# A change to a kernel

A Trainium2 kernel in raw Bass. Each change is traced through the code before it is run; then its result is given, and at the end why.

## The inputs

From the reference program:

~~~python
D_MODEL = 1024
BATCH = 1
SEQ = 256
DEPTH = 2
DEC_BATCH = 8
DEC_SEQ = 1
PAST_LEN = 256
PAGE_SIZE = 128
N_HEADS = 4
HEAD_DIM = 64
V_DIM = 2 * HEAD_DIM
QK_W = N_HEADS * 2 * HEAD_DIM
ATTN_W = N_HEADS * V_DIM
POOL_WINDOWS = (2, 4, 8, 16)
N_POOL_GROUPS = len(POOL_WINDOWS)
POOL_W = D_MODEL // 2
POOL_GROUP_W = POOL_W // N_POOL_GROUPS
POOL_BUF = max(POOL_WINDOWS) - 1
N_BRANCH = 2
IN_COLS = 2 * QK_W + ATTN_W + POOL_W + N_BRANCH * D_MODEL
N_BUCKETS = 32
MAX_DISTANCE = 128
D_FF = 2816
N_EXPERTS = 8
TOP_K = 2
D_EXPERT = 3584
N_DENSE = (DEPTH + 1) // 2
N_MOE = DEPTH // 2
Q_BLOCK = 128
EPS = 1e-6
kernel_name = "hybrid_diffattn_pool_gated_decoder_step"
F32 = jnp.float32
_drawn_inputs = setup_inputs
def setup_inputs(seed: int = 0) -> dict:
    key = jax.random.key(seed)
    ks = iter(jax.random.split(key, 40))
    def nrm(shape, scale):
        return jax.random.normal(next(ks), shape, F32) * scale
    n_pages = PAST_LEN // PAGE_SIZE
    n_used = DEC_BATCH * n_pages
    n_phys = n_used + max(1, n_used // 4)
    perm = jax.random.permutation(next(ks), n_phys)
    page_table = perm[:n_used].reshape(DEC_BATCH, n_pages).astype(jnp.int32)
    D = D_MODEL
    return {
        "x_prompt": nrm((BATCH, SEQ, D), 1.0),
        "x_sample": nrm((DEC_BATCH, DEC_SEQ, D), 1.0),
        "c_prompt": nrm((BATCH, D), 1.0),
        "c_sample": nrm((DEC_BATCH, D), 1.0),
        "cache_k": nrm((DEPTH, n_phys, PAGE_SIZE, N_HEADS, 2, HEAD_DIM), 1.0),
        "cache_v": nrm((DEPTH, n_phys, PAGE_SIZE, N_HEADS, V_DIM), 1.0),
        "state_pool": nrm((DEPTH, DEC_BATCH, POOL_BUF, POOL_W), 1.0),
        "page_table": page_table,
        "rel_bias": nrm((N_BUCKETS, N_HEADS), 0.5),
        "w_ada": nrm((DEPTH, D, 6 * D), 0.5 * D ** -0.5),
        "b_ada": nrm((DEPTH, 6 * D), 0.02),
        "g_mix": 1.0 + nrm((DEPTH, D), 0.02),
        "g_ffn": 1.0 + nrm((DEPTH, D), 0.02),
        "w_in": nrm((DEPTH, D, IN_COLS), D ** -0.5),
        "q_norm": 1.0 + nrm((DEPTH, 2, HEAD_DIM), 0.02),
        "k_norm": 1.0 + nrm((DEPTH, 2, HEAD_DIM), 0.02),
        "diff_lambda": nrm((DEPTH, 4, HEAD_DIM), 0.1),
        "subln": 1.0 + nrm((DEPTH, V_DIM), 0.02),
        "w_pool": nrm((DEPTH, N_POOL_GROUPS, POOL_GROUP_W, POOL_GROUP_W), POOL_GROUP_W ** -0.5),
        "pool_scale": 1.0 + nrm((DEPTH, POOL_W), 0.1),
        "w_branch": nrm((DEPTH, ATTN_W + POOL_W, D), (ATTN_W) ** -0.5),
        "w_out": nrm((DEPTH, D, D), D ** -0.5),
        "w_ff_gate": nrm((N_DENSE, D, D_FF), D ** -0.5),
        "w_ff_up": nrm((N_DENSE, D, D_FF), D ** -0.5),
        "w_ff_down": nrm((N_DENSE, D_FF, D), D_FF ** -0.5),
        "w_router": nrm((N_MOE, D, N_EXPERTS), D ** -0.5),
        "w_exp_gate": nrm((N_MOE, N_EXPERTS, D, D_EXPERT), D ** -0.5),
        "w_exp_up": nrm((N_MOE, N_EXPERTS, D, D_EXPERT), D ** -0.5),
        "w_exp_down": nrm((N_MOE, N_EXPERTS, D_EXPERT, D), D_EXPERT ** -0.5),
    }
def setup_inputs(seed=0):
    import zlib
    import numpy as np
    out = dict(_drawn_inputs(seed))
    spreads = {}
    factors = {'g_mix': 2.958,
     'g_ffn': 4.344,
     'q_norm': 7.171,
     'k_norm': 3.015,
     'diff_lambda': 2.977,
     'subln': 6.955}
    for name, (base, spread) in spreads.items():
        noise = np.random.default_rng([zlib.crc32(name.encode()), seed]).standard_normal(out[name].shape)
        drawn = base * np.exp(spread * noise) if base else spread * noise
        out[name] = __import__('jax').numpy.asarray(drawn.astype(out[name].dtype))
    for name, factor in factors.items():
        out[name] = (out[name] * factor).astype(out[name].dtype)
    return out
~~~

## The kernel

This version passes the check below. Parts that the changes do not touch are left out, as marked.

~~~python
from collections import namedtuple
from contextlib import ExitStack
import numpy as np
import concourse.bass as bass
from concourse import mybir
F32 = mybir.dt.float32
I32 = mybir.dt.int32
ALU = mybir.AluOpType
ACT = mybir.ActivationFunctionType
AX = mybir.AxisListType
P = 128
LAYERS = 2
D = 1024
DC = D // P
S = 256
NS = 8
T = S + NS
NC = 1 + NS
# ... lines 19 to 33 left out
E = 8
CAP = 96
BODY = 7
BODIES = FE // P // BODY
WIDE = BODY * P
SLICE = WIDE // 4
TILES = CAP // 32
TURNS = E * BODIES
# ... lines 42 to 61 left out
    half = BUCKETS // 2
# ... lines 63 to 65 left out
def constants():
    c = np.zeros((P, CW), np.float32)
    def put(name, a):
# ... lines 69 to 88 left out
    put("slot", np.tile(np.arange(CAP), (P, 1)))
    put("slot_col", np.arange(P).reshape(P, 1) % 32 + 32 * np.arange(TILES).reshape(1, TILES))
    put("first", np.tile(np.arange(8, 0, -1), (P, 1)))
# ... lines 92 to 94 left out
    put("fold", np.tile(np.eye(32)[:, 0:E], (4, 1)))
# ... lines 96 to 99 left out
    put("inv", np.tile(i.reshape(1, 64), (P, 1)))
# ... lines 101 to 103 left out
        self.engine, self.sem, self.n = engine, sem, 0
# ... lines 105 to 108 left out
def build(nc, A, O, const_in):
    ctx = ExitStack()
    with ctx:
# ... lines 112 to 115 left out
        bank = [ctx.enter_context(nc.psum_tensor(f"bank{i}", [P, 512], F32)) for i in range(8)]
# ... lines 117 to 121 left out
        mod = sb("mod", [P, 48, NC])
# ... lines 123 to 135 left out
        zeros = sb("zeros", [P, 256])
# ... lines 137 to 144 left out
        def layout(parts, at=0):
# ... lines 146 to 157 left out
        def const(name, rows=P):
            return cst[0:rows, CO[name][0]:CO[name][1]]
        ident, ones, halves, before = const("ident"), const("ones"), const("halves"), const("before")
        inv_count = const("inv").rearrange("p (g t) -> p g t", g=H)
        PRO = layout([("x_tok", [P, 2, D]), ("xs_tok", [NS, D]), ("c_tok", [NC, D]), ("c_act", [NC, D]),
# ... lines 163 to 165 left out
        ATT = layout([("q_raw", [P, H, T]), ("qz", [P, 2, H, S]), ("q_s", [P, H, NS]), ("kT", [P, H, T]),
                      ("vT", [P, H, T]), ("u_ext", [P, H, BUF + S]), ("u_s", [P, H, NS]), ("u_last", [P, H, 23]),
                      ("yT", [P, H, T]), ("gate", [P, GC, T]), ("v_tok", [P, 2, 512]), ("k_tok", [P, 2, 512]),
# ... lines 169 to 173 left out
        oT = ATT["q_raw"]
        q_wide = [ATT["gate"].rearrange("p a b -> p (a b)")[:, 8 * T:8 * T + 2048].rearrange("p (b n) -> p b n", b=4),
                  sq[:, :, :].rearrange("p a b -> p (a b)")[:, 0:2048].rearrange("p (b n) -> p b n", b=4)]
        o_sq = ATT["prob"].rearrange("p a b -> p (a b)")[:, 0:2 * T].rearrange("p (a b) -> p a b", a=2)
        scr_a = sq[:, :, :].rearrange("p a b -> p (a b)")[:, 0:4 * 271].rearrange("p (g t) -> p g t", g=4)
# ... lines 179 to 189 stand in the diff
        x_tok_s = flat["silu"][0:NS, 0:D]
        gate_tok = flat["act"][:, 0:D]
        gate_tok_s = flat["h_tok"][0:NS, 2 * D:3 * D]
        picked = [[v[:, i * D:(i + 1) * D] for i in range(2)] + [flat["h_tok"][0:NS, j * D:(j + 1) * D]]
                  for j, v in enumerate((hT_flat, sq_flat))]
# ... lines 195 to 200 stand in the diff
        def slot(s):
            if s < RING:
                return ring[:, s, :, :]
            return extra[:, s - RING, :].rearrange("p (c n) -> p c n", c=DC)
        def wide(s):
# ... lines 206 to 212 left out
        def pair_cols(s):
            return ring[:, s:s + 2, :, :].rearrange("p s c n -> p (s c n)").rearrange("p (c n) -> p c n", c=DC)
        def pair(s):
            return ring[:, s:s + 2, :, :].rearrange("p s c n -> p s (c n)")
        h_rows = nc.dram_tensor("h_rows", [E * T, D], F32, kind="Internal").ap()
# ... lines 218 to 224 stand in the diff
                 exp_out a_ready a_mm aT_out av_mm o_out raw_s_mm raw_s_out top_s_ready exp_s_out prob_s_ready a_s_mm
                 a_s_out o_s_out o_square o_sum_mm o_root o_ready d_ready pool_mm y_ready branch_out x_new silu_out
                 act_out y_mm y_added route_mm logits_out sel_ready rank_mm routed h_got_mm h_got_out put_y_mm
                 final_mm final_out stored dve_step kv_used v_turned eps_set h_scaled pb_mm pb_out w_pool_in pooled
                 exp_two v_out_u got_ready gu_used d_used gu_mm silu_e act_e turned y_out put_ready routing_mm
                 wide_out turn_mm turn_out all_up_mm all_act_raw all_y_mm all_added all_cmb_mm all_cmb h_put
                 h_in_ready y_stored y_kept y_got scaled gate_mm gate_tok_out out_stored""".split()
# ... lines 232 to 304 left out
        def experts(dve, step, f, act_t, silu, add_f, read_mod):
# ... lines 306 to 309 left out
            dve.tensor_copy(F["wt_wide"], bank[6][:, 0:T]).then_inc(s.logits_kept, 1)
# ... lines 311 to 324 left out
            step(dve.scalar_tensor_tensor(out=logit, in0=F["one"], scalar=-3.0e38, in1=logit, op0=ALU.mult, op1=ALU.add))
# ... lines 326 to 328 left out
            dve.tensor_tensor(F["sel"][:, 0:3, :], F["sel"][:, 0:3, :], valid.to_broadcast([P, 3, E]), ALU.mult).then_inc(s.sel_ready, 1)
# ... lines 330 to 368 left out
            step(dve.tensor_tensor(key, F["two"], at(1).to_broadcast([P, 3, E]), ALU.mult))
            dve.tensor_tensor(F["wt"], F["wt"], key, ALU.add).then_inc(s.wt_ready, 1)
            base = Step(dve, s.scaled)
# ... lines 372 to 378 left out
                    dve.scalar_tensor_tensor(out=F["put"][:, t, :], in0=bank[5][:, 0:T],
                                             scalar=const("slot_col")[:, t:t + 1], in1=F["wt_wide"],
                                             op0=ALU.is_equal, op1=ALU.mult).then_inc(s.put_ready, 1)
            def add_picked(i):
                rows = min(P, T - i * P)
                x = x_tok[:, i, :] if i < 2 else x_tok_s
                gate = gate_tok if i < 2 else gate_tok_s
                for j in range(2):
                    base(dve.scalar_tensor_tensor(out=picked[j][i], in0=picked[j][i], scalar=m[0:rows, i, j:j + 1], in1=gate,
                                                  op0=ALU.mult, op1=ALU.mult))
                    base(dve.tensor_tensor(x, x, picked[j][i], ALU.add))
            most = dve.value_load(most_i[0:1, 0:1], min_val=0, max_val=T)
            with dve.If(most < CAP + 1):
                for m_ in range(TURNS):
                    e, b = m_ // BODIES, m_ % BODIES
                    for t in range(TILES):
                        dve.wait_ge(s.silu_e, TILES * m_ + t + 1)
                        if m_:
                            dve.wait_ge(s.turned, TILES * (m_ - 1) + t + 1)
                        dve.tensor_tensor(F["act_tok"][:, t, :].rearrange("p (i n) -> p n i", i=BODY),
                                          bank[t][:, SLICE:2 * SLICE].rearrange("p (n i) -> p n i", i=BODY),
                                          F["silu_tok"][:, t, :].rearrange("p (n i) -> p n i", i=BODY),
                                          ALU.mult).then_inc(s.act_e, 1)
                    if m_ >= 2:
                        dve.wait_ge(s.d_used, BODY * (m_ - 1))
                    for t in range(TILES):
                        dve.wait_ge(s.act_e, TILES * m_ + t + 1)
                        dve.transpose(F["actT"][:, m_ % 2, t, :], F["act_tok"][:, t, :]).then_inc(s.turned, 1)
# ... lines 407 to 409 left out
                            dve.tensor_copy(dst, src[0:E, 0:T]).then_inc(s.turn_out, 1)
                    if b == 2 and e < E - 1:
                        read_rows(e + 1)
                    if e == E - 1:
                        if b == 1:
# ... lines 415 to 436 stand in the diff
                step(dve.memset(f, 0.0))
                for dst, src in ((F["rankT"], bank[7]), (F["wtT"], bank[5])):
                    dve.wait_ge(s.turn_mm, 1)
                    dve.tensor_copy(dst, src[0:E, 0:T]).then_inc(s.turn_out, 1)
                for e in range(E):
# ... lines 442 to 444 left out
                with dve.Fori(0, E) as e:
                    with dve.Fori(0, BODIES) as b:
                        n = e * BODIES + b
                        for c in range(BODY):
                            dve.wait_ge(s.silu_e, n * BODY + (c + 1))
                            if c < BODY - 1:
                                dve.wait_ge(s.all_up_mm, n * (BODY - 1) + (c + 1))
# ... lines 452 to 454 left out
                            dve.wait_ge(s.all_act_raw, n * BODY + (c + 1))
                            dve.tensor_tensor(act_t[:, c, :], act_t[:, c, :], all_cmb[:, bass.ds(e, 1), :].rearrange("p e n -> p (e n)"),
                                              ALU.mult).then_inc(s.act_e, 1)
                        for j in range(DC):
                            if j < DC - 1:
                                dve.wait_ge(s.all_y_mm, n * (DC - 1) + (j + 1))
                            else:
                                dve.wait_ge(s.d_used, n * BODY + BODY)
# ... lines 463 to 467 left out
                for i in range(3):
                    rows = min(P, T - i * P)
                    for half in range(2):
# ... lines 471 to 474 left out
                        elif i == 1:
                            r.then_inc(s.final_out, 2)
                        else:
                            r.then_inc(s.final_out, 2)
        @block.sync
        def _(sp):
            cached = []
            for n, (key, src) in enumerate(stream):
                if key[0] in PAIRED:
                    if key[2] % 2 == 0:
                        if n >= RING:
                            sp.wait_ge(s.pages_used, freed(n + 1 - RING))
                        sp.dma_start(pair_cols(n % RING), src).then_inc(page_in[n % RING], 16)
                    continue
                if n >= RING:
                    sp.wait_ge(s.pages_used, freed(n - RING))
                if key[0] != "v":
                    sp.dma_start(slot(n % RING), src).then_inc(page_in[n % RING], 16)
                    continue
                if not cached:
                    sp.wait_ge(s.inputs_in, INPUTS)
                    cached = [sp.value_load(table[0:1, i:i + 1], min_val=0, max_val=PHYS - 1) for i in range(NS * PAGES)]
                for j in range(PAGES):
                    sp.dma_start(wide(n % RING)[:, 512 * j:512 * j + 512],
                                 A["cache_v"][key[1]][bass.ds(cached[PAGES * key[2] + j], 1)].rearrange(
                                     "o p h e -> (o p) (h e)")).then_inc(page_in[n % RING], 16)
            def gate_up_pages(m):
                e, b = m // BODIES, m % BODIES
                for r in range(DC):
                    for half, w in ((0, A["w_exp_gate"]), (1, A["w_exp_up"])):
                        at = eslot[2 * r + half]
                        if m:
                            sp.wait_ge(s.gu_used, DC * (m - 1) + r + 1)
                        else:
                            sp.wait_ge(s.pages_used, STRAIGHT - RING + 2 * r + 2)
                        sp.dma_start(wide(at)[:, 0:WIDE],
                                     w[0, e, r * P:(r + 1) * P, b * WIDE:(b + 1) * WIDE]).then_inc(page_in[at], 16)
            def down_pages(m):
                e, b = m // BODIES, m % BODIES
                rows = A["w_exp_down"][0, e, b * WIDE:(b + 1) * WIDE, :].rearrange("(p i) d -> p (i d)", i=BODY)
                for i in range(0, BODY, 2):
                    n = min(2, BODY - i)
                    at = eslot[2 * DC + i]
                    if m:
                        sp.wait_ge(s.d_used, BODY * (m - 1) + i + n)
                    elif at < RING:
                        sp.wait_ge(s.pages_used, STRAIGHT - RING + 2 * DC + i + n)
                    else:
                        sp.wait_ge(s.x_new, 3 * DC)
                        sp.wait_ge(s.pooled, LAYERS)
                    sp.dma_start(run(at, n), rows[:, i * D:(i + n) * D]).then_inc(page_in[at], 16)
            for m in range(TURNS):
                gate_up_pages(m)
# ... lines 528 to 537 stand in the diff
        @block.gpsimd
        def _(pool):
            rows = PRO["vec_a"], PRO["vec_b"]
            for dst, src in (
                    (rows[0][0:96, :], A["b_ada"].rearrange("l (j p) -> (l j) p", p=P)),
# ... lines 543 to 548 left out
                pool.dma_start(dst, src).then_inc(s.vectors_in, 16)
            for dst, src in (
# ... lines 551 to 554 left out
                pool.dma_start(dst, src).then_inc(s.inputs_in, 16)
            pool.wait_ge(s.eps_set, 3)
            pool.dma_start(w_route[:, :, 0:E], A["w_router"][0].rearrange("(c p) e -> p c e", p=P)).then_inc(s.inputs_in, 16)
            pool.wait_ge(s.inputs_in, INPUTS)
            page = [pool.value_load(table[0:1, i:i + 1], min_val=0, max_val=PHYS - 1) for i in range(NS * PAGES)]
            stores = 0
            for l in range(LAYERS):
                for b in range(NS):
                    pool.dma_start(O[7][l, b:b + 1, 0:BUF - 1, :], A["state_pool"][l, b:b + 1, 1:BUF, :]).then_inc(s.stored, 16)
# ... lines 564 to 570 left out
            for l in range(LAYERS):
# ... lines 572 to 583 left out
                for i in range(NS * PAGES):
                    if i == KV_RING:
                        pool.wait_ge(s.ks_ready, l + 1)
                        pool.dma_start(q_rows[NS * l:NS * l + NS, :], ATT["qs_tok"]).then_inc(s.q_kept, 16)
                        pool.wait_ge(s.q_kept, 16 * (l + 1))
                        pool.dma_start(q_wide[0], q_rows[NS * l:NS * l + 4, :].partition_broadcast(P)).then_inc(s.q_low_in, 16)
                        pool.wait_ge(s.d_ready, l + 1)
                        pool.dma_start(q_wide[1], q_rows[NS * l + 4:NS * l + NS, :].partition_broadcast(P)).then_inc(s.q_high_in, 16)
# ... lines 592 to 608 left out
                if l == 0:
                    pool.wait_ge(s.eps_set, 3)
                    for e in range(E):
                        for rows in h_rows[e * T:e * T + CAP, :], y_rows[e * CAP:(e + 1) * CAP, :]:
                            pool.dma_start(rows.rearrange("r (a n) -> r a n", a=4),
                                           zeros[0:CAP, :].unsqueeze(1).broadcast_to([CAP, 4, 256])).then_inc(s.stored, 16)
                            stores += 1
            pool.wait_ge(s.routed, 2)
            pool.wait_ge(s.tok_out, 12)
            for i in range(3):
                rows = min(P, T - i * P)
                for j in range(2):
                    pool.indirect_dma_start(h_rows, bass.IndirectOffsetOnAxis(ap=row_of[0:rows, j, i:i + 1], axis=0),
                                            FFN["h_tok"][0:rows, i, :], None).then_inc(s.h_put, 16)
# ... lines 623 to 631 left out
        def _(act):
            act.dma_start(PRO["c_tok"][0:1, :], A["c_prompt"]).then_inc(s.c_in, 16)
            act.dma_start(PRO["c_tok"][1:NC, :], A["c_sample"]).then_inc(s.c_in, 16)
            act.dma_start(cst[:, 0:2 * P], const_in[:, 0:2 * P]).then_inc(s.c_in, 16)
            act.dma_start(PRO["x_tok"], A["x_prompt"][0].rearrange("(i p) d -> p i d", p=P)).then_inc(s.tokens_in, 16)
            act.dma_start(PRO["xs_tok"], A["x_sample"].rearrange("b t d -> (b t) d")).then_inc(s.tokens_in, 16)
            act.dma_start(cst[:, 2 * P:WHOLE], const_in[:, 2 * P:WHOLE]).then_inc(s.rest_in, 16)
            act.dma_start(cst[0:NS, WHOLE:CW], const_in[0:NS, WHOLE:CW]).then_inc(s.rest_in, 16)
            act.wait_ge(s.c_in, 16 * 3)
# ... lines 641 to 645 left out
            def norm(n):
# ... lines 647 to 659 left out
                if n == 2 * LAYERS - 1:
                    act.wait_ge(s.pooled, LAYERS)
                    for i in range(3):
                        rows = min(P, T - i * P)
                        x = x_tok[:, i, :] if i < 2 else x_tok_s
                        for half in range(2):
                            act.wait_ge(s.tok_mm, 2 * i + half + 1)
                            act.copy(x[:, 512 * half:512 * half + 512], bank[2 * i + half][0:rows, :]).then_inc(s.tok_out, 1)
# ... lines 668 to 671 left out
            for l in range(LAYERS):
# ... lines 673 to 706 left out
                def read_k(i):
# ... lines 708 to 710 left out
                    act.copy(ATT["k_tok"][:, i, :], bank[7 - i][:, :]).then_inc(s.k_out, 1)
                def read_a(h):
# ... lines 713 to 715 left out
                    act.copy(ATT["aT"][:, h % 2, :], bank[h % 2][:, 0:384]).then_inc(s.aT_out, 1)
# ... lines 717 to 720 left out
                for g in range(GC):
# ... lines 722 to 727 left out
                    act.wait_ge(s.pages_used, used_up("z", l, 16 + g))
                    if g == 8:
                        act.wait_ge(s.raw_ready, NS * l + 4)
                    act.activation(ATT["gate"][:, g, :], bank[2 + g % 2][:, 0:T], ACT.Tanh, scale=0.5).then_inc(s.gate_out, 1)
# ... lines 732 to 759 left out
                if l == 0:
                    touch(ACT.Silu)
                    k = 0
                    for n in FF_GROUPS:
                        for c in range(n):
                            act.wait_ge(s.pages_used, used_up("gate", 0, k))
                            if c == 0:
                                act.wait_ge(s.act_out, k) if k else act.wait_ge(s.pooled, 1)
                            act.activation(FFN["silu"][:, c, :], bank[c % 2][:, 0:T], ACT.Silu).then_inc(s.silu_out, 1)
                            k += 1
                else:
                    touch(ACT.Exp)
                    for half in range(2):
                        act.wait_ge(s.tok_mm, 6 + half + 1)
                        for i in range(3):
                            rows = min(P, T - i * P)
                            act.copy(FFN["h_tok"][0:rows, i, :].rearrange("p (g r n) -> p r g n", g=4, r=DC)[:, 4 * half:4 * half + 4, :, :],
                                     bank[2 * i + half][0:rows, :].rearrange("p (r g n) -> p r g n", r=4, g=4)).then_inc(s.tok_out, 1)
                    act.wait_ge(s.logits_out, 1)
                    act.activation(FFN["max"][:, :, 3:4], FFN["max"][:, :, 3:4], ACT.Exp).then_inc(s.exp_two, 1)
                    touch(ACT.Silu)
                    act.wait_ge(s.routed, 1)
                    def read_y(e):
                        act.wait_ge(s.d_used, BODY * BODIES * (e + 1))
                        if e:
                            act.wait_ge(s.y_stored, 64 * e)
                        act.copy(FFN["y"][:, 0:2, :], bank[3][:, :].rearrange("p (t n) -> p t n", t=2)).then_inc(s.y_out, 1)
                        act.copy(FFN["y"][:, 2, :], bank[4][:, 0:S]).then_inc(s.y_out, 1)
                    def store_y(e):
                        act.wait_ge(s.y_out, 2 * (e + 1))
                        for q in range(4):
                            act.dma_start(y_rows[e * CAP:(e + 1) * CAP, q * S:(q + 1) * S].rearrange("(t r) n -> r t n", t=TILES),
                                          FFN["y"][32 * q:32 * q + 32, :, :]).then_inc(s.y_stored, 16)
                    def load_h(e):
                        if e == 1:
                            act.wait_ge(s.h_put, 16 * 6)
                        else:
                            act.wait_ge(s.h_got_out, TILES * e)
                        for g in range(4):
                            act.dma_start(h_in[32 * g:32 * g + 32, :, :],
                                          h_rows[e * T:e * T + CAP, g * S:(g + 1) * S].rearrange("(t r) n -> r t n", t=TILES)
                                          ).then_inc(s.h_in_ready, 16)
                    most = act.value_load(most_i[0:1, 0:1], min_val=0, max_val=T)
                    with act.If(most < CAP + 1):
                        for m in range(TURNS):
                            e, b = m // BODIES, m % BODIES
                            for t in range(TILES):
                                if t < TILES - 1:
                                    act.wait_ge(s.gu_mm, (TILES - 1) * m + t + 1)
                                else:
                                    act.wait_ge(s.gu_used, DC * (m + 1))
                                act.activation(FFN["silu_tok"][:, t, :], bank[t][:, 0:SLICE], ACT.Silu).then_inc(s.silu_e, 1)
                            if b == 0 and e:
                                read_y(e - 1)
                                store_y(e - 1)
                            if b == 1 and e < E - 1:
                                load_h(e + 1)
                            if m == 1:
# ... lines 818 to 833 stand in the diff
                                act.wait_ge(s.gu_mm, n * BODY + (c + 1))
                                act.activation(FFN["silu"][:, c, :], bank[c % 2][:, 0:T], ACT.Silu).then_inc(s.silu_e, 1)
        @block.tensor
        def _(pe):
            used = [0]
# ... lines 839 to 847 left out
            def column(out, w, x, ready=None):
# ... lines 849 to 852 left out
                mm.then_inc(s.pages_used, 1)
            def modulation(l, n, b):
# ... lines 855 to 860 left out
                mm.then_inc(s.pages_used, 1)
            pe.wait_ge(s.c_in, 16 * 3)
# ... lines 863 to 869 left out
            pe.wait_ge(s.tokens_in, 16 * 2)
            for c in range(DC):
# ... lines 872 to 875 left out
                pe.transpose(bank[2 + c % 4][:, S:T], PRO["xs_tok"][:, c * P:(c + 1) * P], ident[0:NS, 0:NS]).then_inc(s.x_mm, 1)
            for n in range(4, 8):
                modulation(0, n, 0)
            pe.wait_ge(s.vectors_in, VECTORS)
            pe.transpose(bank[6][:, 0:112], PRO["vec_a"], ident[0:112, 0:112])
            pe.transpose(bank[6][:, 112:142], PRO["vec_b"], ident[0:30, 0:30]).then_inc(s.vec_mm, 1)
            def sums(n):
                if n % 2:
                    pe.wait_ge(s.sq_added, n // 2 + 1)
# ... lines 885 to 893 left out
            for n in range(8, 16):
                modulation(0, n, 0)
                if n in (13, 14):
                    if n == 13:
                        pe.wait_ge(s.inputs_in, INPUTS)
# ... lines 899 to 904 left out
            pe.wait_ge(s.rest_in, 16 * 2)
# ... lines 906 to 915 left out
            for l in range(LAYERS):
# ... lines 917 to 922 left out
                def z(i):
# ... lines 924 to 940 left out
                    mm.then_inc(s.pages_used, 1)
# ... lines 942 to 971 left out
                def values(b):
# ... lines 973 to 985 left out
                    mm.then_inc(s.pages_used, 1)
# ... lines 987 to 1080 left out
                for j in range(8):
# ... lines 1082 to 1086 left out
                    mm.then_inc(s.pages_used, 1)
                out_bank = (0, 1, 6)
                for j in range(8):
# ... lines 1090 to 1096 left out
                    mm.then_inc(s.pages_used, 1)
# ... lines 1098 to 1106 left out
                def full_down(n, k, adds):
                    downs = [page("down", l, k + c) for c in range(n)]
                    for j in range(DC):
                        if j >= 3 or adds:
                            pe.wait_ge(s.y_added, adds + max(j - 2, 0))
                        for c in range(n):
# ... lines 1113 to 1116 left out
                            if j == DC - 1:
                                mm.then_inc(s.pages_used, 1)
# ... lines 1119 to 1127 left out
            for i in range(3):
                rows = min(P, T - i * P)
                for half in range(2):
# ... lines 1131 to 1133 left out
                    t.then_inc(s.tok_mm, 1)
            def turn_h(c):
# ... lines 1136 to 1138 left out
                if c % 4 == 3:
                    tr.then_inc(s.tok_mm, 1)
# ... lines 1141 to 1147 left out
            pe.wait_ge(s.tok_out, 6)
# ... lines 1149 to 1155 left out
            pe.wait_ge(s.logits_kept, 1)
# ... lines 1157 to 1166 left out
            pe.matmul(bank[6][:, 320:320 + 4 * E], before, FFN["sel"][:, :, :].rearrange("p i e -> p (i e)"), start=True, stop=False,
                      skip_group_check=True)
            for j in range(3):
                mm = pe.matmul(bank[6][:, 320 + (j + 1) * E:320 + 4 * E].rearrange("p (i e) -> p i e", e=E), ones,
                               FFN["sel"][:, j, :].unsqueeze(1).broadcast_to([P, 3 - j, E]), start=False, stop=(j == 2),
# ... lines 1172 to 1175 left out
            def turn_routing():
                for src, dst in ((FFN["rank"], bank[7]), (FFN["wt"], bank[5])):
                    for i in range(3):
                        rows = min(P, T - i * P)
                        t = pe.transpose(dst[0:E, i * P:i * P + rows], src[0:rows, i, :], ident[0:rows, 0:rows])
# ... lines 1181 to 1183 left out
            def gather():
                pe.wait_ge(s.got_ready, 3)
                pe.wait_ge(s.tok_out, 12)
                for t in range(TILES):
                    for i in range(3):
                        rows = min(P, T - i * P)
                        for g in range(4):
                            mm = pe.matmul(bank[3 + t][32 * g:32 * g + 32, 0:S],
                                           FFN["got"][0:rows, i, 32 * t:32 * t + 32],
                                           FFN["h_tok"][0:rows, i, g * S:(g + 1) * S],
# ... lines 1194 to 1205 stand in the diff
                    if samples:
                        mm = pe.transpose(bank[5 + c // 4][0:NS, (c % 4) * P:(c % 4 + 1) * P], mod[:, 40 + c, 1:NC], ident)
                    else:
                        mm = pe.matmul(bank[5 + c // 4][:, (c % 4) * P:(c % 4 + 1) * P],
# ... lines 1210 to 1215 stand in the diff
                for r in range(DC):
                    at = eslot[2 * r]
                    pe.wait_ge(page_in[at], landed[at] + 16 * (m + 1))
                    pe.wait_ge(page_in[at + 1], landed[at + 1] + 16 * (m + 1))
                    w = pair(at)[:, :, 0:WIDE]
                    for t in range(TILES):
                        if r == 0 and m:
                            pe.wait_ge(s.act_e, TILES * (m - 1) + t + 1)
                        if r == 0 and m % BODIES == 0:
                            pe.wait_ge(s.h_got_out, TILES * e + t + 1)
                        for g in range(4):
                            mm = pe.matmul(bank[t][32 * g:32 * g + 32, 0:2 * SLICE].rearrange("p (s n) -> p s n", s=2),
                                           tokens[:, t, 32 * r:32 * r + 32], w[:, :, SLICE * g:SLICE * (g + 1)],
                                           start=(r == 0), stop=(r == DC - 1), skip_group_check=True)
                        if r == DC - 1 and t < TILES - 1:
                            mm.then_inc(s.gu_mm, 1)
                    mm.then_inc(s.gu_used, 1)
            def down_turn(m):
                e = m // BODIES
                if m % BODIES == 0:
                    if e:
                        pe.wait_ge(s.y_out, 2 * e)
                pe.wait_ge(s.turned, TILES * (m + 1))
                for i in range(BODY):
# ... lines 1240 to 1242 left out
                    for t in range(TILES):
                        for q in range(4):
                            mm = pe.matmul(bank[3 + t // 2][32 * q:32 * q + 32, (t % 2) * S:(t % 2 + 1) * S],
                                           FFN["actT"][:, m % 2, t, 32 * i:32 * i + 32], wide(at)[:, q * S:(q + 1) * S],
                                           start=(m % BODIES == 0 and i == 0 and t != 1), stop=(m % BODIES == BODIES - 1 and i == BODY - 1),
                                           skip_group_check=True)
# ... lines 1249 to 1263 stand in the diff
            pe.wait_ge(s.routed, 1)
            most = pe.value_load(most_i[0:1, 0:1], min_val=0, max_val=T)
            with pe.If(most < CAP + 1):
                for m in range(TURNS + 1):
                    if m < TURNS:
                        gate_up_turn(m)
                    if m == 0:
                        pe.wait_ge(s.wt_ready, 1)
# ... lines 1272 to 1279 left out
            with pe.Else():
                pe.wait_ge(s.h_got_out, TILES)
                pe.wait_ge(s.wt_ready, 1)
                turn_routing()
                pe.wait_ge(s.turn_out, 2)
                for e in range(E):
                    if e:
                        pe.wait_ge(s.all_cmb, e)
                    pe.matmul(bank[7][:, 0:T], chosen(e), FFN["wtT"], start=True, stop=True).then_inc(s.all_cmb_mm, 1)
                with pe.Fori(0, E) as e:
                    with pe.Fori(0, BODIES) as b:
                        n = e * BODIES + b
                        for c in range(BODY):
                            if c >= 2:
                                pe.wait_ge(s.act_e, n * BODY + (c - 1))
# ... lines 1295 to 1308 left out
                        pe.wait_ge(s.act_e, n * BODY + BODY)
                        for j in range(DC):
                            if j >= 4:
                                pe.wait_ge(s.all_added, n * DC + (j - 3))
                            for i in range(BODY):
# ... lines 1314 to 1318 left out
                                if j == DC - 1:
                                    mm.then_inc(s.d_used, 1)
# ... lines 1321 to 1332 left out
        def _(dve):
# ... lines 1334 to 1339 left out
            dve.memset(zeros[:, :], 0.0).then_inc(s.eps_set, 1)
# ... lines 1341 to 1356 left out
            dve.wait_ge(s.inputs_in, INPUTS)
            step(dve.tensor_copy(PRO["rb_rows"].rearrange("p (b h m) -> p b h m", b=NS, h=H),
                                 PRO["rb"].unsqueeze(1).unsqueeze(3).broadcast_to([BUCKETS + 1, NS, H, 2])))
            dve.tensor_copy(PRO["rb_wide"], PRO["rb"].unsqueeze(2).broadcast_to([BUCKETS + 1, H, P])).then_inc(s.wide_ready, 1)
# ... lines 1361 to 1393 left out
            def read_mod(l, b, first, last, spare, n=16):
                at = S * (first // 8 % 2) if n == 8 else 0
                dve.wait_ge(s.pages_used, used_up("ada", l, last))
# ... lines 1397 to 1407 left out
            for l in range(LAYERS):
# ... lines 1409 to 1425 left out
                def read_z(i):
                    dve.wait_ge(s.pages_used, used_up("z", l, i))
# ... lines 1428 to 1461 left out
                def past_scores(b):
                    dve.wait_ge(s.q_low_in if b < 4 else s.q_high_in, 16 * (l + 1))
# ... lines 1464 to 1542 left out
                def sample_weights():
# ... lines 1544 to 1546 left out
                    dve.tensor_copy(ATT["new_wide"], prob_s[:, PAST:PAST + 1].to_broadcast([64, P])).then_inc(s.prob_s_ready, 1)
# ... lines 1548 to 1596 left out
                for half in range(2):
                    dve.wait_ge(s.pages_used, used_up("v", l, 4 * half + 3))
# ... lines 1599 to 1618 left out
                for j in range(8):
                    dve.wait_ge(s.pb_mm, 8 * l + j + 1)
                    gate = ATT["gate"][:, 8 + j, :]
# ... lines 1622 to 1626 left out
                for j in range(8):
                    dve.wait_ge(s.pages_used, used_up("branch", l, j))
                    step(dve.scalar_tensor_tensor(out=hT[:, j, :], in0=ATT["gate"][:, j, :], scalar=1.0, in1=bank[4 + j % 2][:, 0:T],
                                                  op0=ALU.add, op1=ALU.mult))
                    dve.tensor_tensor(hT[:, j, :], hT[:, j, :], ATT["gate"][:, 8 + j, :], ALU.add).then_inc(s.branch_out, 1)
# ... lines 1632 to 1695 left out
~~~

## The check

Each version is built for the chip and then run in the instruction-level simulator with its race detector on. The run must end, and the outputs must be finite and agree with the reference within bounds. A version can fail by a data race, a semaphore race, a deadlock, NaN or inf, wrong values, a read of memory that it has not written, or a refusal by the build. The simulator fills memory that was never written with NaN and refuses most reads of bytes that still belong to an earlier tile.

## Change 1, to the kernel above

~~~diff
--- before.py
+++ after.py
@@ -179,11 +179,13 @@
         scr_b = sq[:, :, :].rearrange("p a b -> p (a b)")[:, 4 * 271:7 * 271].rearrange("p (g t) -> p g t", g=3)
         FFN = layout([("extra", [P, EXTRA, D]), ("silu", [P, BODY, T]), ("act", [P, BODY, T]), ("fT", [P, DC, T]),
                       ("h_tok", [P, 3, D]), ("h_got", [P, TILES, DC * 32]), ("y", [P, TILES, S]), ("got", [P, 3, CAP]),
-                      ("put", [P, TILES, T]), ("silu_tok", [P, TILES, SLICE]), ("act_tok", [P, TILES, SLICE]),
+                      ("put", [P, TILES, T]), ("silu_act", [P, 2 * TILES * SLICE]),
                       ("actT", [P, 2, TILES, SLICE]), ("wt_wide", [P, T]), ("rankT", [E, T]), ("wtT", [E, T]),
                       ("logit", [P, 3, E]), ("rank", [P, 3, E]), ("sel", [P, 4, E]), ("wt", [P, 3, E]),
                       ("one", [P, 3, E]), ("two", [P, 3, E]), ("key", [P, 3, E]), ("max", [P, 3, 4]),
                       ("most", [P, 1]), ("tmp_s", [P, DC, NS])])
+        FFN["silu_tok"], FFN["act_tok"] = (
+            FFN["silu_act"][:, i * TILES * SLICE:(i + 1) * TILES * SLICE].rearrange("p (t n) -> p t n", t=TILES) for i in range(2))
         flat = {n: FFN[n].rearrange("p a b -> p (a b)") for n in ("fT", "silu", "act", "h_tok")}
         hT_flat, sq_flat, xT_flat = (v[:, :, :].rearrange("p a b -> p (a b)") for v in (hT, sq, xT))
         x_tok = flat["fT"][:, 0:2 * D].rearrange("p (i d) -> p i d", i=2)
@@ -195,6 +197,7 @@
         h_in = xT_flat[:, 0:TILES * S].rearrange("p (t n) -> p t n", t=TILES)
         h_got = [FFN["h_got"], xT_flat[:, TILES * S:2 * TILES * S].rearrange("p (t n) -> p t n", t=TILES)]
         all_cmb = FFN["h_tok"].rearrange("p a b -> p (a b)")[:, 0:E * T].rearrange("p (e n) -> p e n", e=E)
+        y_gated = FFN["silu_act"][:, 0:TILES * S].rearrange("p (t n) -> p t n", t=TILES)
         y_out = layout([("y_out", [P, 3, D])])["y_out"]
         most_i = sb("most_i", [P, 1], I32)
         extra = FFN["extra"]
@@ -218,7 +221,7 @@
         y_rows = nc.dram_tensor("y_rows", [E * CAP, D], F32, kind="Internal").ap()
         q_rows = nc.dram_tensor("q_rows", [LAYERS * NS, 512], F32, kind="Internal").ap()
         bias_dram = nc.dram_tensor("bias_rows", [P, H * WL], F32, kind="Internal").ap()
-        names = """logits_kept wt_ready sq_added q_kept q_low_in q_high_in inputs_in vectors_in tokens_in rest_in tok_mm tok_out c_in pages_used
+        names = """y_gated logits_kept wt_ready sq_added q_kept q_low_in q_high_in inputs_in vectors_in tokens_in rest_in tok_mm tok_out c_in pages_used
                  silu_c c_mm c_out x_mm x_out vec_mm vec_out wide_ready bias_mm bias_out bias_wrote lam_exp state_mm
                  state_out mod_out square_out sum_mm root_out h_ready z_out gate_out qk_square qk_sum_mm qk_root
                  qk_ready qs_mm ks_ready raw_ready v_mm v_out k_mm k_out vs_mm vs_out score_mm score_out top_ready
@@ -415,22 +418,28 @@
                             make_put()
                         if b == 2:
                             dve.wait_ge(s.y_got, 16 * 6)
-                            dve.wait_ge(s.gate_tok_out, 4)
+                            dve.wait_ge(s.gate_tok_out, 5)
                             add_picked(0)
                         if b == 3:
                             add_picked(1)
                             add_picked(2)
-                for q in range(4):
-                    n = slice(S * q, S * q + S)
-                    dve.wait_ge(s.put_y_mm, 2)
-                    base(dve.tensor_tensor(y_out[:, 0:2, n], bank[(0, 1, 2, 5)[q]][:, :].rearrange("p (i n) -> p i n", i=2),
-                                           gate_tok[:, n].unsqueeze(1).broadcast_to([P, 2, S]), ALU.mult))
-                    dve.tensor_tensor(y_out[:, 0:2, n], y_out[:, 0:2, n], x_tok[:, :, n], ALU.add).then_inc(s.final_out, 1)
-                for q in range(4):
-                    n = slice(S * q, S * q + S)
+                dve.wait_ge(s.d_used, BODY * TURNS)
+                gate = zeros[:, 0:S].unsqueeze(1)
+                dve.tensor_tensor(y_gated[:, 0:2, :], bank[3][:, :].rearrange("p (t n) -> p t n", t=2),
+                                  gate.broadcast_to([P, 2, S]), ALU.mult).then_inc(s.y_gated, 1)
+                dve.wait_ge(s.y_out, 2 * E - 1)
+                dve.tensor_tensor(y_gated[:, 2, :], bank[4][:, 0:S], zeros[:, 0:S], ALU.mult).then_inc(s.y_gated, 1)
+                for i in range(2):
+                    dve.wait_ge(s.put_y_mm, i + 1)
+                    for half in range(2):
+                        n = slice(512 * half, 512 * half + 512)
+                        dve.tensor_tensor(y_out[:, i, n], bank[(0, 1, 2, 5)[2 * i + half]][:, :], x_tok[:, i, n],
+                                          ALU.add).then_inc(s.final_out, 1)
+                for half in range(2):
+                    n = slice(512 * half, 512 * half + 512)
                     dve.wait_ge(s.put_y_mm, 3)
-                    base(dve.tensor_tensor(y_out[0:NS, 2, n], bank[(6, 7, 3, 4)[q]][0:NS, 0:S], gate_tok_s[:, n], ALU.mult))
-                    dve.tensor_tensor(y_out[0:NS, 2, n], y_out[0:NS, 2, n], x_tok_s[:, n], ALU.add).then_inc(s.final_out, 1)
+                    base(dve.tensor_tensor(y_out[0:NS, 2, n], bank[6 + half][0:NS, :], gate_tok_s[:, n], ALU.mult))
+                    dve.tensor_tensor(y_out[0:NS, 2, n], y_out[0:NS, 2, n], x_tok_s[:, n], ALU.add).then_inc(s.final_out, 2)
             with dve.Else():
                 dve.wait_ge(s.tok_out, 6)
                 dve.wait_ge(s.h_put, 16 * 6)
@@ -528,10 +537,9 @@
                 if m:
                     down_pages(m - 1)
             down_pages(TURNS - 1)
-            for half in range(2):
-                n = slice(512 * half, 512 * half + 512)
-                sp.wait_ge(s.final_out, 2 * half + 2)
-                sp.dma_start(O[0][0].rearrange("(i p) d -> p i d", p=P)[:, :, n], y_out[:, 0:2, n]).then_inc(s.out_stored, 16)
+            for i in range(2):
+                sp.wait_ge(s.final_out, 2 * i + 2)
+                sp.dma_start(O[0][0, i * P:(i + 1) * P, :], y_out[:, i, :]).then_inc(s.out_stored, 16)
             sp.wait_ge(s.final_out, 8)
             sp.dma_start(O[1].rearrange("b t d -> (b t) d"), y_out[0:NS, 2, :]).then_inc(s.out_stored, 16)
             sp.wait_ge(s.out_stored, 16 * 3)
@@ -818,16 +826,22 @@
                                 for half in range(2):
                                     act.wait_ge(s.gate_mm, half + 1)
                                     act.copy(gate_tok[:, 512 * half:512 * half + 512], bank[5 + half][:, :]).then_inc(s.gate_tok_out, 1)
+                                act.wait_ge(s.gate_mm, 3)
+                                act.copy(zeros[:, 0:S], bank[7][:, 0:S]).then_inc(s.gate_tok_out, 1)
                             if m == 2:
                                 for half in range(2):
-                                    act.wait_ge(s.gate_mm, 2 + half + 1)
+                                    act.wait_ge(s.gate_mm, 3 + half + 1)
                                     act.copy(gate_tok_s[:, 512 * half:512 * half + 512], bank[5 + half][0:NS, :]).then_inc(s.gate_tok_out, 1)
                             if b == 1 and e == E - 1:
                                 act.wait_ge(s.y_stored, 64 * (E - 1))
                                 act.sem_inc(s.y_kept, 1)
                                 act.wait_ge(s.routing_mm, 1)
                                 act.copy(FFN["wt_wide"], bank[6][:, 0:T]).then_inc(s.wide_out, 1)
-                        read_y(E - 1)
+                        act.wait_ge(s.d_used, BODY * TURNS)
+                        act.wait_ge(s.y_stored, 64 * (E - 1))
+                        act.copy(FFN["y"][:, 2, :], bank[4][:, 0:S]).then_inc(s.y_out, 1)
+                        act.wait_ge(s.y_gated, 1)
+                        act.copy(FFN["y"][:, 0:2, :], bank[3][:, :].rearrange("p (t n) -> p t n", t=2)).then_inc(s.y_out, 1)
                     with act.Else():
                         with act.Fori(0, TURNS) as n:
                             for c in range(BODY):
@@ -1194,12 +1208,12 @@
                                            start=(i == 0), stop=(i == 2), skip_group_check=True)
                     mm.then_inc(s.h_got_mm, 1)
             def spread_routing(e):
-                pe.wait_ge(s.gate_tok_out, 4)
+                pe.wait_ge(s.gate_tok_out, 5)
                 pe.matmul(bank[5][:, 0:T], chosen(e), FFN["rankT"], start=True, stop=True)
                 pe.matmul(bank[6][:, 0:T], chosen(e), FFN["wtT"], start=True, stop=True).then_inc(s.routing_mm, 1)
             def spread_gate(samples):
                 if samples:
-                    pe.wait_ge(s.gate_tok_out, 2)
+                    pe.wait_ge(s.gate_tok_out, 3)
                 else:
                     pe.wait_ge(s.turn_out, 2)
                 for c in range(DC):
@@ -1210,6 +1224,12 @@
                                        mod[:, 40 + c, 0:1].to_broadcast([P, P]), ident, start=True, stop=True)
                     if c % 4 == 3:
                         mm.then_inc(s.gate_mm, 1)
+                if not samples:
+                    for c in range(DC):
+                        q = c // 2
+                        mm = pe.matmul(bank[7][32 * q:32 * q + 32, (c % 2) * P:(c % 2 + 1) * P],
+                                       mod[:, 40 + c, 0:1].to_broadcast([P, 32]), ident, start=True, stop=True)
+                    mm.then_inc(s.gate_mm, 1)
             def gate_up_turn(m):
                 e = m // BODIES
                 tokens = h_got[e % 2]
@@ -1249,15 +1269,19 @@
                     mm.then_inc(s.d_used, 1)
             def scatter():
                 pe.wait_ge(s.put_ready, TILES)
-                pe.wait_ge(s.y_out, 2 * E)
                 pe.wait_ge(s.act_e, TILES * TURNS)
                 for i in range(3):
                     rows = min(P, T - i * P)
+                    y = y_gated if i < 2 else FFN["y"]
                     for t in range(TILES):
+                        if i == 0:
+                            pe.wait_ge(s.y_gated, t // 2 + 1)
+                        if i == 2 and t == 0:
+                            pe.wait_ge(s.y_out, 2 * E)
                         for q in range(4):
-                            b, at = ((0, 1, 2, 5)[q], S * i) if i < 2 else ((6, 7, 3, 4)[q], 0)
-                            mm = pe.matmul(bank[b][0:rows, at:at + S], FFN["put"][32 * q:32 * q + 32, t, i * P:i * P + rows],
-                                           FFN["y"][32 * q:32 * q + 32, t, :], start=(t == 0), stop=(t == TILES - 1),
+                            mm = pe.matmul(bank[((0, 1), (2, 5), (6, 7))[i][q // 2]][0:rows, S * (q % 2):S * (q % 2) + S],
+                                           FFN["put"][32 * q:32 * q + 32, t, i * P:i * P + rows],
+                                           y[32 * q:32 * q + 32, t, :], start=(t == 0 and q % 2 == 0), stop=(t == TILES - 1),
                                            skip_group_check=True)
                     mm.then_inc(s.put_y_mm, 1)
             gather()
~~~

### Trace

1. The hunks in order.
- Layout: `silu_tok` and `act_tok` become the halves of `silu_act` [P, 1344]; SLICE = 896/4 = 224, TILES = 3.
- `y_gated`: view of `silu_act[:, 0:768]`. New semaphore `y_gated`.
- DVE: `gate_tok_out` wait 4 → 5; the tail multiplies `bank[3]`, `bank[4]` by `zeros` into `y_gated`, then reads banks 0, 1, 2, 5 and 6, 7; `final_out` increments regrouped.
- SP: prompt stores per token block `i`.
- ACT: `bank[7]` copied into `zeros[:, 0:S]`; `gate_mm` waits shifted; `read_y(E - 1)` replaced by two reordered copies.
- PE: `gate_tok_out` waits 5 and 3; eight new matmuls into `bank[7]`; `scatter` takes new waits, banks, columns and `start` flags.

2. Space and views. `silu_act` holds 2 × 672 floats, the same as the two tiles it replaces. `y_gated` needs 768 ≤ 1344: all of `silu_tok` (0:672) and 96 columns of `act_tok`. In bounds.

3. Can `y_gated` be written while the old tenants are live? TURNS = 56. The writes follow `dve.wait_ge(s.d_used, BODY * TURNS)` = 392. `d_used` takes 7 per turn, so 392 is the end of `down_turn(55)`, which began with `pe.wait_ge(s.turned, TILES * (m + 1))` = 168. That covers every transpose reading `act_tok`; each transpose waited on `act_e`, whose instruction read `silu_tok` after `silu_e`. The chain closes the overwrite.

4. `gate_mm` and `gate_tok_out` counts. `spread_gate(False)` gives 1 at c = 3, 2 at c = 7, 3 after the new loop; `spread_gate(True)` gives 4 and 5. ACT waits 1, 2, 3 at m = 1 and `3 + half + 1` = 4, 5 at m = 2. `gate_tok_out` reaches 1, 2 (`gate_tok`), 3 (`zeros`), 4, 5 (`gate_tok_s`). The sample spread waits 3, DVE and `spread_routing` wait 5. Each semaphore has one incrementing engine, and all values are reachable.

5. New `bank[7]` matmuls. c = 0: partitions 0:32, columns 0:128; c = 1: 0:32, 128:256; c = 4: 64:96, 0:128; c = 7: 96:128, 128:256. The stationary operand is [128, 32], the moving `ident` [128, 128], the output [32, 128]. All are single matmuls with `start=True`; a second start clears bits, not data. Quadrant q gets gate columns 256q to 256q+255, the layout of `y`, where `down_turn` puts `wide(at)[:, q * S:(q + 1) * S]` on partitions 32q. Is `rankT` still being read from `bank[7]`? `pe.wait_ge(s.turn_out, 2)` opens the function and covers both DVE copies. These matmuls share all 128 rows and differ only in column tile.

6. Reuse of `zeros`. The last printed readers are the layer-0 Pool DMAs into `h_rows` and `y_rows`, which increment `s.stored`. Does a wait on `stored` precede `act.copy(zeros[:, 0:S], bank[7][:, 0:S])`? No printed line waits on it; Pool lines 592 to 608 and 623 to 631 are left out, so this step yields no finding either way. The DVE read of `zeros` at the tail follows `gate_tok_out` ≥ 5 at e = 7, b = 2, which includes increment 3.

7. ACT against DVE on banks 3 and 4. Both wait `d_used` 392. ACT reads `bank[4]` first; `y_out` stands at 14 after seven `read_y`, so it becomes 15 = `2 * E - 1`, which DVE waits for before its `bank[4]` read. DVE reads `bank[3]` first and raises `y_gated` to 1, which ACT waits for before its own `bank[3]` copy (`y_out` 16). Neither first access waits on the other engine, so there is no cycle, and each bank has one reader at a time. Each DVE instruction takes one PSUM input. `y_stored` ≥ 448 frees `FFN["y"]`.

8. `scatter` waits. i = 0: t = 0, 1 wait `y_gated` 1, t = 2 waits 2. i = 2 waits `y_out` 16 before reading `FFN["y"]`. Banks 0, 1, 2 were last read by ACT and DVE at turn 55, covered by `act_e` ≥ 168. Banks 5 and 6 were last read by `make_put` and the `wt_wide` copy; `put_ready` ≥ 3 covers `make_put`, which reads `wt_wide`. `bank[7]` was copied before `gate_tok_out` 3, which PE waited for. These close.

9. `scatter` flags. For i = 0, t = 0: q = 0 writes `bank[0][:, 0:256]` with start; q = 1 writes `bank[0][:, 256:512]` without start; q = 2 and 3 do the same in `bank[1]`. The Trainium skill, "PSUM — Partial Sum Buffer", states that the first start clears the bits of the whole bank over the written quadrants, so q = 1 overwrites, and t = 1, 2 accumulate. Run in order, the values are right.

10. `scatter` row tiles. The operands are `FFN["put"][32 * q:32 * q + 32, t, ...]` and `y[32 * q:32 * q + 32, t, :]`: K = 32 starting at partition 32q, so q selects the row tile. The Trainium skill, "TensorE: Matmul & The Clock Gate", states that such matmuls in distinct row groups run concurrently, starting a few nanoseconds apart. The removed line chose `(0, 1, 2, 5)[q]` or `(6, 7, 3, 4)[q]`: one bank per row tile. The new index is `[i][q // 2]`. At i = 0, t = 0, q = 0 (rows 0:32) and q = 1 (rows 32:64) both write `bank[0]`, partitions 0:128, all four quadrants; q = 2 and 3 both write `bank[1]`. i = 1 repeats this in banks 2 and 5, i = 2 in banks 6 and 7 on quadrant 0. Does a wait separate them? The only waits in the loop stand before `for q in range(4)` and name `y_gated` and `y_out`; the only increment is `put_y_mm` after all twelve matmuls. The PSUM page cited in step 9 states that different row tiles may not access one bank at the same time, that software must synchronise them, and that disjoint columns still collide. Program order of starts and ends does not prevent overlap. This is an unordered pair of TensorE writes in one bank × quadrant, whenever the `most < CAP + 1` branch runs; 264 tokens × 2 picks over 8 experts average 66 against CAP = 96, so that branch is the expected one.

11. DVE tail and stores. i = 0 reads banks 0, 1 after `put_y_mm` 1 while PE writes 2, 5; i = 1 reads 2, 5 after 2; samples read 6, 7 after 3. `final_out` runs 1, 2, 3, 4, then 6, 8; SP waits 2, 4, 8. In the Else branch the printed increments are 2 for i = 1 and i = 2, which fits block-wise stores; the i = 0 line is left out. Counts agree.

12. Weighing. Counts, shapes, values and cross-engine orders close in steps 2 to 5, 7 to 9 and 11. The `zeros` overwrite of step 6 is undecided and, if unordered, would also be a data race, met earlier. The bank sharing of step 10 holds on every schedule of the If branch. A build refusal of that pattern is not supported by any printed line. The forecast is a PSUM bank conflict at the q = 1 matmul of `scatter`, i = 0, t = 0, in `bank[0]`.

Verdict before the run: it fails with a data race (chance of passing: 10 in 100).

### Result

The version failed with a data race.

~~~text
PsumBankConflict: PSUM bank conflict (core 0): PE WRITE(bank0) and the earlier PE WRITE(bank0) both use PSUM bank 0, partitions 0-31, and nothing orders them: the earlier instruction is PE instruction #7947 and engine PE is only synchronized with PE instructions through #7946. PSUM collision: two Tensor Engine matmuls from different row tiles (stationary operands at SBUF partitions 0 and 32, tiling mode 32x128) write the same PSUM bank quadrant (partitions 0-127 and 0-127) without ordering. The PE array runs different row tiles of one tiling mode concurrently; on trn2 this is NRT error 1004 (PSUM_COLLISION) at 4 or more fp32 columns per matmul and silently wrong sums at 1-2 columns.
Prior Instruction I-12861 :  PE Matmult wait:S[y_gated]>=1 out=[dt.float32@bank0_set:[[512, 128], [1, 256]]] in=[dt.float32@area_set+16616:[[21600, 32], [1, 256]], dt.float32@area_set+15824:[[21600, 32], [1, 128]]] start_tensor_calc=True stop_tensor_calc=False tile_size=(32, 128) tile_position=(0, 0) 
Current Instruction I-12862 :  PE Matmult out=[dt.float32@bank0_set+256:[[512, 128], [1, 256]]] in=[dt.float32@area_set+707816:[[21600, 32], [1, 256]], dt.float32@area_set+707024:[[21600, 32], [1, 128]]] start_tensor_calc=False stop_tensor_calc=False tile_size=(32, 128) tile_position=(32, 0) 
~~~

## Trying a fix

Step 10 found it: I-12861 is q = 0 (stationary partition 0, `bank0_set`), I-12862 is q = 1 (partition 32, `bank0_set+256`). Each q needs its own bank within a block; alternating two sets of four keeps the block-wise tail, with waits where banks are reused.

~~~diff
--- before.py
+++ after.py
@@ -432,13 +432,17 @@
                 for i in range(2):
                     dve.wait_ge(s.put_y_mm, i + 1)
-                    for half in range(2):
-                        n = slice(512 * half, 512 * half + 512)
-                        dve.tensor_tensor(y_out[:, i, n], bank[(0, 1, 2, 5)[2 * i + half]][:, :], x_tok[:, i, n],
-                                          ALU.add).then_inc(s.final_out, 1)
-                for half in range(2):
-                    n = slice(512 * half, 512 * half + 512)
+                    for q in range(4):
+                        n = slice(S * q, S * q + S)
+                        added = dve.tensor_tensor(y_out[:, i, n], bank[((0, 1, 2, 5), (6, 7, 3, 4))[i][q]][:, 0:S],
+                                                  x_tok[:, i, n], ALU.add)
+                        if q % 2:
+                            added.then_inc(s.final_out, 1)
+                        else:
+                            base(added)
+                for q in range(4):
+                    n = slice(S * q, S * q + S)
                     dve.wait_ge(s.put_y_mm, 3)
-                    base(dve.tensor_tensor(y_out[0:NS, 2, n], bank[6 + half][0:NS, :], gate_tok_s[:, n], ALU.mult))
-                    dve.tensor_tensor(y_out[0:NS, 2, n], y_out[0:NS, 2, n], x_tok_s[:, n], ALU.add).then_inc(s.final_out, 2)
+                    base(dve.tensor_tensor(y_out[0:NS, 2, n], bank[(0, 1, 2, 5)[q]][0:NS, 0:S], gate_tok_s[:, n], ALU.mult))
+                    dve.tensor_tensor(y_out[0:NS, 2, n], y_out[0:NS, 2, n], x_tok_s[:, n], ALU.add).then_inc(s.final_out, 1)
             with dve.Else():
                 dve.wait_ge(s.tok_out, 6)
@@ -1277,10 +1281,12 @@
                         if i == 0:
                             pe.wait_ge(s.y_gated, t // 2 + 1)
+                        if i == 1 and t == 0:
+                            pe.wait_ge(s.y_out, 2 * E)
                         if i == 2 and t == 0:
-                            pe.wait_ge(s.y_out, 2 * E)
+                            pe.wait_ge(s.final_out, 2)
                         for q in range(4):
-                            mm = pe.matmul(bank[((0, 1), (2, 5), (6, 7))[i][q // 2]][0:rows, S * (q % 2):S * (q % 2) + S],
+                            mm = pe.matmul(bank[((0, 1, 2, 5), (6, 7, 3, 4))[i % 2][q]][0:rows, 0:S],
                                            FFN["put"][32 * q:32 * q + 32, t, i * P:i * P + rows],
-                                           y[32 * q:32 * q + 32, t, :], start=(t == 0 and q % 2 == 0), stop=(t == TILES - 1),
+                                           y[32 * q:32 * q + 32, t, :], start=(t == 0), stop=(t == TILES - 1),
                                            skip_group_check=True)
                     mm.then_inc(s.put_y_mm, 1)
~~~

Each bank now serves one row tile. `y_out` 16 and `y_gated` 2 free banks 3 and 4 before block 1; `final_out` 2 frees 0, 1, 2 and 5 before the samples. Counts still reach 2, 4 and 8. The remaining risk is the left-out `Step` body, which likely waits at once, and a fault after scatter that the first stop hid. The `zeros` overwrite was already executed without a report. Chance of passing: 86 in 100.

The patched version passed the check.

The run confirms the separate banks with their waits and counts as one patch; no hunk was tested alone, and the patched version was not run on a chip. It cures the fault and keeps block-wise stores. It gives up the half-row DVE additions, the early start of block 1, now behind `y_out` 16, and overlap of the sample matmuls with block 0's reads. The forecast guessed at the left-out `Step` body.

## Why change 1 failed

The rule stands in the Trainium skill, "PSUM — Partial Sum Buffer": different row tiles may not write one bank at the same time, and software must synchronise them. Before the change, `(0, 1, 2, 5)[q]` and `(6, 7, 3, 4)[q]` gave each row tile its own bank.

A chip would be harmed: the page reports error 1004 at four or more fp32 columns, and these matmuls write 256.

The trace in hindsight. Step 10 decided it. On recount 1344, 768, `y_out` 15 and 16 and the average of 66 hold. Step 3 is false in its turn count, and steps 7 and 8 repeat its numbers: with D_EXPERT = 3584, which the left-out `FE` likely equals, `BODIES = FE // P // BODY` is 4, so TURNS is 32 and not 56. `BODY * TURNS` is then 224 and not 392, the last turn is 31 and not 55, and the `turned` and `act_e` counts are 96 and not 168. The waits are written in the same expressions, so the orders these steps close still hold.

Step 6 left the `zeros` overwrite open. The patched version keeps that copy and passes, so the race detector found no fault in it on this run; the line that orders it is still unprinted. Step 11's count for the Else branch rested on the left-out i = 0 line, and step 10 expected the If branch, which the message confirms. The block-wise tail of the If branch, which the failing run never finished, now passes in its patched form; the Else branch was not exercised.

To carry over. When a change re-indexes the PSUM output of matmuls whose operands are sliced at 32-partition offsets, list the bank written by each row tile. Two row tiles of one tiling mode may not write one bank and quadrant unordered, even at disjoint columns: put a wait or an explicit drain between them, or use separate banks.
